# A change to a kernel

A Trainium2 kernel in raw Bass. Each change is traced through the code before it is run; then its result is given, and at the end why.

## The inputs

From the reference program:

~~~python
D_MODEL = 1024
BATCH = 1
SEQ = 512
DEPTH = 1
N_FOURIER_GROUPS = 4
FOURIER_GROUP_DIM = 128
FOURIER_WIDTH = N_FOURIER_GROUPS * FOURIER_GROUP_DIM
DIL_PATTERNS = ((128, 1), (512, 4), (2048, 16))
N_DIL_GROUPS = 3
HEADS_PER_DIL_GROUP = 4
DIL_HEAD_DIM = 64
DIL_HEADS = N_DIL_GROUPS * HEADS_PER_DIL_GROUP
DIL_WIDTH = DIL_HEADS * DIL_HEAD_DIM
DIL_OUT_WIDTH = HEADS_PER_DIL_GROUP * DIL_HEAD_DIM
MEM_LEN = 256
MEM_HEADS = 4
MEM_HEAD_DIM = 128
MEM_WIDTH = MEM_HEADS * MEM_HEAD_DIM
N_BRANCHES = 3
COL_A_END = FOURIER_WIDTH
COL_B_END = COL_A_END + 3 * DIL_WIDTH
COL_C_END = COL_B_END + MEM_WIDTH
COL_TOTAL = COL_C_END + N_BRANCHES * D_MODEL
REL_BUCKETS = 32
REL_MAX_DIST = 1024
PEER_HEADS = 8
PEER_KEYS = 128
PEER_EXPERTS = PEER_KEYS * PEER_KEYS
PEER_QUERY_DIM = 128
PEER_HALF = PEER_QUERY_DIM // 2
PEER_TOPK = 16
PEER_CHUNK = 128
ALPHA = (2.0 * DEPTH) ** 0.25
BETA = (8.0 * DEPTH) ** -0.25
LN_EPS = 1e-5
NEG_INF = -1e30
_drawn_inputs = setup_inputs
def setup_inputs(seed: int = 0) -> dict:
    key = jax.random.key(seed)
    ks = jax.random.split(key, 24)
    f32 = jnp.float32
    def nrm(k, shape, scale):
        return jax.random.normal(k, shape, f32) * scale
    return {
        "x": nrm(ks[0], (BATCH, SEQ, D_MODEL), 1.0),
        "mem": nrm(ks[1], (BATCH, MEM_LEN, D_MODEL), 1.0),
        "rel_bias": nrm(ks[2], (REL_BUCKETS, DIL_HEADS), 0.5),
        "ln0_g": 1.0 + nrm(ks[3], (D_MODEL,), 0.02),
        "ln0_b": nrm(ks[4], (D_MODEL,), 0.02),
        "w_in": nrm(ks[5], (DEPTH, D_MODEL, COL_TOTAL), D_MODEL ** -0.5),
        "b_in": nrm(ks[6], (DEPTH, COL_TOTAL), 0.02),
        "w_a": nrm(ks[7], (DEPTH, FOURIER_WIDTH, D_MODEL), FOURIER_WIDTH ** -0.5),
        "w_b": nrm(ks[8], (DEPTH, DIL_OUT_WIDTH, D_MODEL), DIL_OUT_WIDTH ** -0.5),
        "w_c": nrm(ks[9], (DEPTH, MEM_WIDTH, D_MODEL), MEM_WIDTH ** -0.5),
        "w_mem_kv": nrm(ks[10], (DEPTH, D_MODEL, 2 * MEM_WIDTH), D_MODEL ** -0.5),
        "w_o": nrm(ks[11], (DEPTH, D_MODEL, D_MODEL), BETA * D_MODEL ** -0.5),
        "ln1_g": 1.0 + nrm(ks[12], (DEPTH, D_MODEL), 0.02),
        "ln1_b": nrm(ks[13], (DEPTH, D_MODEL), 0.02),
        "w_pq": nrm(ks[14], (DEPTH, D_MODEL, PEER_HEADS * PEER_QUERY_DIM), D_MODEL ** -0.5),
        "sub_keys1": nrm(ks[15], (DEPTH, PEER_KEYS, PEER_HALF), PEER_HALF ** -0.5),
        "sub_keys2": nrm(ks[16], (DEPTH, PEER_KEYS, PEER_HALF), PEER_HALF ** -0.5),
        "u_tab": nrm(ks[17], (DEPTH, PEER_EXPERTS, D_MODEL), D_MODEL ** -0.5),
        "v_tab": nrm(ks[18], (DEPTH, PEER_EXPERTS, D_MODEL), BETA),
        "ln2_g": 1.0 + nrm(ks[19], (DEPTH, D_MODEL), 0.02),
        "ln2_b": nrm(ks[20], (DEPTH, D_MODEL), 0.02),
    }
def setup_inputs(seed=0):
    import zlib
    import numpy as np
    out = dict(_drawn_inputs(seed))
    spreads = {}
    factors = {'b_in': 3.191, 'ln2_g': 2.836, 'ln2_b': 2.949}
    for name, (base, spread) in spreads.items():
        noise = np.random.default_rng([zlib.crc32(name.encode()), seed]).standard_normal(out[name].shape)
        drawn = base * np.exp(spread * noise) if base else spread * noise
        out[name] = __import__('jax').numpy.asarray(drawn.astype(out[name].dtype))
    for name, factor in factors.items():
        out[name] = (out[name] * factor).astype(out[name].dtype)
    return out
~~~

## The kernel

This version passes the check below. Parts that the changes do not touch are left out, as marked.

~~~python
from contextlib import ExitStack
import math
import numpy as np
import concourse.bass as bass
from concourse import mybir
F32 = mybir.dt.float32
F32R = mybir.dt.float32r
F16 = mybir.dt.float16
U32 = mybir.dt.uint32
I32 = mybir.dt.int32
ALU = mybir.AluOpType
ACT = mybir.ActivationFunctionType
AX = mybir.AxisListType
P = 128
# ... lines 15 to 18 left out
GT = 2
GW = GT * P
DK = D // P
MEM = 256
CHUNK = 256
# ... lines 24 to 28 left out
HD = 64
# ... lines 30 to 35 left out
ALPHA = 2.0 ** 0.25
EPS = 1e-5
RSQRT_GUESS = float(0x5F3759DF)
HEADS = 8
TOPK = 16
KEYS = 128
# ... lines 42 to 44 left out
GATHER = (0, 1)
DENSE = (2, 3)
DN = len(DENSE) * HEADS
GN = len(GATHER) * HEADS
STEPS = DN + GN
ROWS = 5
TAB_RING = 3
KEY_ROWS = KEYS
CHUNKS = 2
CW = KEYS // CHUNKS
BT = 8
BATCHES = GW // BT
LAG = TOPK + 9
PAIRS_IN = GN * TOPK + LAG
TOP_AT = 6
GATE_UP = 2.0 ** 15
# ... lines 61 to 69 stand in the diff
ZA, QK, VV, QC, GA = range(0, 2), range(2, 8), range(8, 11), range(11, 13), range(13, 25)
SPLIT = list(QK) + list(QC)
PAIRS = TILES * DIL_HEADS
BRANCH_ORDER = [(2 * jj + i, b) for jj in range(DK // 2) for b in range(3) for i in range(2)]
BRANCH_AT = {key: n for n, key in enumerate(BRANCH_ORDER)}
SIGS = 4
# ... lines 76 to 83 left out
def x_pairs(c, b):
    return chunk_pairs(c) + X_PAIRS[c] * b // BATCHES
def v_pairs(c, i):
    return x_pairs(c, BATCHES) + V_PAIRS[c] * i // CW
class Units:
    def __init__(self):
        self.index, self.bank, self.reader, self.ordinal, self.before = {}, {}, {}, {}, {}
        self.emptied = {"act": 0, "dve": 0}
        self.owner = [None] * BANKS
        self.turn = 0
    def add(self, key, reader, bank=None, width=1):
        if bank is None:
            bank, self.turn = self.turn, (self.turn + 1) % BANKS
        self.before[key] = {self.owner[b] for b in range(bank, bank + width)} - {None}
        for b in range(bank, bank + width):
            self.owner[b] = key
        self.index[key], self.bank[key], self.reader[key] = len(self.index), bank, reader
        self.emptied[reader] += 1
        self.ordinal[key] = self.emptied[reader]
# ... lines 103 to 114 left out
def query_units(g):
# ... lines 116 to 120 left out
    return out + score_units(g, HEADS - 1)
def tail_units():
    first, second = gate_units(0), gate_units(1)
    return (first + out_units(0) + second[:EARLY_NEXT] + query_units(0) + second[EARLY_NEXT:] + out_units(1)
            + query_units(1))
def dense_units():
    out = []
    for e in range(CW):
# ... lines 129 to 136 stand in the diff
                out.append((("S", (c + 1) * CW + i), "act"))
    return out
def plan():
    u = Units()
# ... lines 141 to 172 left out
    for i in range(PAIRS + 1):
        if i + 1 < PAIRS:
            u.add(("S0", i + 1), "act", bank=2 * ((i + 1) % 2), width=2)
        if i == PAIRS:
            for n, (key, reader) in enumerate(tail[:EARLY_GATES]):
                u.add(key, reader, bank=n)
        if i >= 1:
            u.add(("O", i - 1), "dve", bank=6 + i % 2)
        if i < PAIRS:
            u.add(("T0", i), "act", bank=4)
            u.add(("T1", i), "dve", bank=5)
# ... lines 184 to 195 stand in the diff
def chunk_of(key):
    what, g = key[0:2]
    if what == "h1T":
        return None
# ... lines 200 to 206 left out
def chunk_plan():
# ... lines 208 to 217 left out
    for key, _ in tail_units():
# ... lines 219 to 223 left out
    for i, (key, last) in enumerate(c):
        slot = i % RING if i < late else (i - late) % LATE_RING
        loads[slot] = loads.get(slot, 0) + 1
        out.append((key, last, slot, held.get(slot), 16 * loads[slot]))
        held[slot] = last
    return out, late
def build(nc, x, mem, rel_bias, ln0_g, ln0_b, w_in, b_in, w_a, w_b, w_c, w_mem_kv, w_o,
          ln1_g, ln1_b, w_pq, sub_keys1, sub_keys2, u_tab, v_tab, ln2_g, ln2_b,
# ... lines 232 to 237 stand in the diff
    units, (chunks, late) = plan(), chunk_plan()
    chunk_at = {c[0]: c for c in chunks}
    ctx = ExitStack()
    with ctx:
        def sb(name, shape, dt=F32):
            return ctx.enter_context(nc.sbuf_tensor(name, shape, dt))
        def sem(name):
            return ctx.enter_context(nc.semaphore(name))
# ... lines 246 to 255 left out
        def at(kb, size):
            return arena[:, kb * K:(kb + size) * K]
# ... lines 258 to 264 left out
        part = at(84, 3).rearrange("p (b s) -> p b s", b=2)
        qT = at(61, 3).rearrange("p (b s) -> p b s", b=2)
        scores = [at(170, 16).rearrange("p (s k) -> p s k", s=GN), at(88, 16).rearrange("p (s k) -> p s k", s=DN)]
        u_ring = at(104, 4 * ROWS).rearrange("p (j d) -> p j d", j=ROWS)
        v_ring = at(124, 4 * ROWS).rearrange("p (j d) -> p j d", j=ROWS)
        ut_ring = at(144, 4 * TAB_RING).rearrange("p (j k e) -> p j k e", j=TAB_RING, k=DK)
        vt_ring = at(156, 4 * TAB_RING).rearrange("p (j d) -> p j d", j=TAB_RING)
        acts = at(40, 64).rearrange("p (e t) -> p e t", e=CW)
# ... lines 273 to 281 stand in the diff
        kT = at(138, 4).rearrange("p (t s) -> p t s", t=4)
        vm = at(142, 4).rearrange("p (m n) -> p m n", m=2)
        v_sb = at(94, 12).rearrange("p (r n) -> p r n", r=TILES)
        B0 = DIL_HEADS * TABLES * P
        bias = arena[:, 66 * K:66 * K + B0].rearrange("p (h j m) -> p h j m", h=DIL_HEADS, j=TABLES)
        prob = at(84, 8).rearrange("p (b k) -> p b k", b=2)
        probT = at(178, 8).rearrange("p (b j q) -> p b j q", b=2, j=8)
        zaT = at(66, 8).rearrange("p (g s) -> p g s", g=4)
# ... lines 290 to 298 left out
        h_back = u_ring[:, 0:GT, :]
# ... lines 300 to 303 left out
        early = sb("early", [P, 768 + 256 + 128 + 128 + 12])
# ... lines 305 to 319 left out
        iota_f, iota_u = sb("iota_f", [P, TOPK]), sb("iota_u", [P, TOPK], U32)
        iota_x = sb("iota_x", [P, KEYS, BT], F16)
        e12 = sb("e12", [P, 2, TOPK])
        keys_of = sb("keys_of", [P, 2, DN, TOPK])
        experts = sb("experts", [P, GN, TOPK], U32)
        neg_max = sb("neg_max", [P, STEPS])
        gate, gate_sum = sb("gate", [P, STEPS, TOPK]), sb("gate_sum", [P, STEPS])
# ... lines 327 to 336 stand in the diff
        gain_in, ln2_in = sem("gain_in"), sem("ln2_in")
        onehot_in, mask_in, chan_in, fourier_in = sem("onehot_in"), sem("mask_in"), sem("chan_in"), sem("fourier_in")
        beta_out, beta_copied, bias_in = sem("beta_out"), sem("beta_copied"), sem("bias_in")
        ring_in = [sem(f"ring_in{j}") for j in range(RING)]
        full = sem("psum_full")
        emptied = {"act": sem("act_emptied"), "dve": sem("dve_emptied")}
        consts = sem("consts")
        split_ready = sem("split_ready")
        h0_ready, h1_ready = sem("h0_ready"), sem("h1_ready")
        nm_ready, exp_ready, prob_ready = sem("nm_ready"), sem("exp_ready"), sem("prob_ready")
        dve_step = sem("dve_step")
        u_landed = [sem(f"u_landed{j}") for j in range(ROWS)]
        v_landed = [sem(f"v_landed{j}") for j in range(ROWS)]
        u_used, v_used = sem("u_used"), sem("v_used")
        ut_landed = [sem(f"ut_landed{j}") for j in range(TAB_RING)]
        vt_landed = [sem(f"vt_landed{j}") for j in range(TAB_RING)]
        vt_used = sem("vt_used")
# ... lines 354 to 361 stand in the diff
        def two_banks(key, lo, hi):
            b = units.bank[key]
            return ps[:, b:b + 2, :].rearrange("p a b -> p (a b)")[:, lo:hi]
        def wait_full(eng, key):
            eng.wait_ge(full, units.index[key] + 1)
        def wait_done(eng, key):
            eng.wait_ge(emptied[units.reader[key]], units.ordinal[key])
# ... lines 369 to 388 left out
        def _(sp):
            row = lambda a: a.rearrange("(a n) -> a n", a=1).broadcast_to([P, D])
            sp.dma_start(mem_sb, mem[0].rearrange("(m p) d -> p m d", p=P)).then_inc(mem_in, 16)
            def load(i):
                key, _, slot, before, _ = chunks[i]
                what, n = key[0:2]
                if before is not None:
                    wait_full(sp, before)
                dst = slot01[:, slot] if slot < 2 else slot23[:, slot - 2]
                cols = slice(n * CHUNK, (n + 1) * CHUNK)
# ... lines 399 to 402 left out
            for r in range(TILES):
                sp.dma_start(h[:, r, :], x_rows[r]).then_inc(x_in, 16)
            for i in range(1, 5):
                load(i)
            wait_full(sp, ("beta", 5))
            sp.dma_start(cos_t, c_cos.rearrange("(r p) s -> p r s", p=P)).then_inc(fourier_in, 16)
            sp.dma_start(sin_t, c_sin.rearrange("(r p) s -> p r s", p=P)).then_inc(fourier_in, 16)
            for i in range(5, 8):
                load(i)
            sp.wait_ge(beta_out, 16)
# ... lines 413 to 416 left out
            wait_full(sp, ("z", 2 * QK[-1] + 1))
            sp.wait_ge(beta_copied, 16)
# ... lines 419 to 424 left out
            wait_full(sp, ("Yo", 1, DK - 1, 2))
            def u_table(e):
                if e >= TAB_RING:
                    wait_full(sp, ("S", e - TAB_RING))
                sp.dma_start(ut_ring[:, e % TAB_RING], u_cols[e]).then_inc(ut_landed[e % TAB_RING], 16)
            def v_table(e):
                if e >= TAB_RING:
                    sp.wait_ge(vt_used, e - TAB_RING + 1)
                sp.dma_start(vt_ring[:, e % TAB_RING, :], v_tab[0, e * KEYS:(e + 1) * KEYS, :]
                             ).then_inc(vt_landed[e % TAB_RING], 16)
            for e in range(TAB_RING):
                u_table(e)
            sp.wait_ge(h1_ready, TILES)
            sp.dma_start(h_kept.rearrange("p (r d) -> p r d", r=GT), h[:, GT:TILES, :]).then_inc(h_out, 16)
# ... lines 439 to 452 stand in the diff
            for n, t in enumerate(GATHER):
                sp.wait_ge(out_ready, n + 1)
                sp.dma_start(out_rows[t], h[:, t, :]).then_inc(out_stored, 16)
            for n, t in enumerate(DENSE):
                sp.wait_ge(out_ready, GT + n + 1)
                sp.dma_start(out_rows[t], h_back[:, n, :]).then_inc(out_stored, 16)
            sp.wait_ge(out_stored, 16 * TILES)
        @block.gpsimd
        def _(pool):
# ... lines 462 to 464 left out
            nc.gpsimd.iota(iota_w, [[1, KEYS], [0, BT]], base=0, channel_multiplier=0).then_inc(consts, 1)
# ... lines 466 to 469 left out
            nc.gpsimd.tensor_copy(iota_x[:], iota_w).then_inc(consts, 1)
# ... lines 471 to 477 left out
            pool.dma_start(gains[:, 0, :], row(ln0_g).broadcast_to([P, D])).then_inc(gain_in, 16)
            pool.dma_start(gains[:, 1, :], row(ln0_b).broadcast_to([P, D])).then_inc(gain_in, 16)
            pool.dma_start(chan, c_chan).then_inc(chan_in, 16)
            v_lo = VV[0] * CHUNK
            pool.dma_start(v_bias, row(b_in[0, v_lo:v_lo + 768]).broadcast_to([P, 768])).then_inc(chan_in, 16)
# ... lines 483 to 485 left out
            pool.dma_start(gains[:, 0, :], row(ln1_g[0]).broadcast_to([P, D])).then_inc(gain_in, 16)
            pool.dma_start(gains[:, 1, :], row(ln1_b[0]).broadcast_to([P, D])).then_inc(gain_in, 16)
# ... lines 488 to 511 left out
        def _(pe):
# ... lines 513 to 519 left out
            def mm(dst, lhsT, rhs, start, stop):
                return nc.tensor.matmul(dst, lhsT, rhs, start=start, stop=stop, skip_group_check=True)
            def product(key, dst, pairs):
                begin(key)
                for n, (lhsT, rhs) in enumerate(pairs):
                    last = mm(dst, lhsT, rhs, n == 0, n == len(pairs) - 1)
                last.then_inc(full, 1)
            def transposes(key, srcs):
                begin(key)
                for n, src in enumerate(srcs):
                    last = nc.tensor.transpose(bank(key, n * P, (n + 1) * P), src, ident[:])
                last.then_inc(full, 1)
# ... lines 532 to 570 left out
            for r in range(TILES):
                for gg in range(2):
                    key = ("PQ", r, gg)
                    begin(key)
                    for g in range(2):
                        last = mm(bank(key, g * 256, (g + 1) * 256), zaT[:, 2 * gg + g, r * P:(r + 1) * P], chan,
                                  True, True)
                    last.then_inc(full, 1)
            wait_done(pe, ("PQ", TILES - 1, 1))
            pe.wait_ge(fourier_in, 32)
            for g in range(4):
                key = ("Y", g)
                begin(key)
                for lo, table, part_of in ((0, cos_t, pq[:, :, g, 0:P]), (EVEN, sin_t, pq[:, :, g, P:2 * P])):
                    for r in range(TILES):
                        last = mm(bank(key, lo, lo + table.shape[2]), part_of[:, r, :], table[:, r, :],
                                  r == 0, r == TILES - 1)
                last.then_inc(full, 1)
            def project_split(n):
                pe.wait_ge(split_ready, 2 * (1 + SPLIT.index(n // 2) + 1))
                high, _, low = split_chunk(n // 2)
                cols = slice((n % 2) * P, (n % 2 + 1) * P)
# ... lines 593 to 600 left out
            def raw_scores(i):
# ... lines 602 to 604 left out
                rows = slice(HD * (hd % 2), HD * (hd % 2) + HD)
                toks = slice(r * P, (r + 1) * P)
                mm(two_banks(key, 768, 1024), zT[:, 12 + hd, toks], kT[:, hd, :], True, True)
                mm(two_banks(key, 0, 512), zT[rows, hd // 2, toks], zT[rows, 6 + hd // 2, :], True, True)
                for g in (1, 2):
                    last = mm(two_banks(key, 384 + 128 * g, 512 + 128 * g), zT[rows, 2 * g + hd // 2, toks],
                              zT[rows, 6 + 2 * g + hd // 2, toks], True, True)
                last.then_inc(full, 1)
            def attended(i):
# ... lines 614 to 622 left out
                for m in range(2):
                    last = mm(bank(key, P, 2 * P), vm[:, m, hd * P:(hd + 1) * P], probT[:, i % 2, 6 + m, :],
                              m == 0, m == 1)
                last.then_inc(full, 1)
            def tail_unit(key):
# ... lines 628 to 657 left out
                elif what == "SC":
# ... lines 659 to 661 left out
                    for i, tile in enumerate(score_tiles(g)[half]):
                        r = tile - GROUPS[g][0]
                        last = mm(bank(key, i * 2 * KEYS, (i + 1) * 2 * KEYS), query(g, n)[:, r * P:(r + 1) * P],
                                  KK[:], True, True)
                    last.then_inc(full, 1)
# ... lines 667 to 693 left out
            wait_done(pe, ("O", PAIRS - 1))
            for key, _ in tail[EARLY_GATES:]:
                tail_unit(key)
            def table_dots(e):
# ... lines 698 to 716 stand in the diff
                        last = mm(y_ps[:, r, half * 512:(half + 1) * 512],
                                  acts[:, e % CW, r * P:(r + 1) * P],
                                  vt_ring[:, e % TAB_RING, half * 512:(half + 1) * 512], e == 0, e == KEYS - 1)
                last.then_inc(vt_used, 1)
            for e in range(CW):
                table_dots(e)
# ... lines 723 to 734 stand in the diff
                        table_dots((c + 1) * CW + i)
        @block.scalar
        def _(sca):
            done = emptied["act"]
            def take(key, dst, src, func=ACT.Copy, **kw):
                wait_full(sca, key)
                nc.scalar.activation(dst, src, func, **kw).then_inc(done, 1)
# ... lines 742 to 750 left out
            wait_done(sca, ("bT",))
            wait_done(sca, ("beta", 5))
# ... lines 753 to 760 left out
            def exps(i):
                sca.wait_ge(nm_ready, i + 1)
                if i >= 2:
                    wait_full(sca, ("T1", i - 2))
# ... lines 765 to 767 left out
                nc.scalar.activation(prob[:, i % 2, 768:1024], two_banks(key, 768, 1024), ACT.Exp, scale=SCALE_C,
                                     bias=nm[:, i % 2, 1:2], accum_out=sums[:, i % 2, 1:2]).then_inc(done, 1)
            exps(0)
            for i in range(PAIRS):
                if i + 1 < PAIRS:
                    exps(i + 1)
                if i >= 2:
                    wait_full(sca, ("O", i - 2))
                take(("T0", i), probT[:, i % 2, 0:4, :], quads(bank(("T0", i))))
            def tail_unit(key):
                what, g = key[0:2]
                if what == "G":
                    j, b = key[2:]
                    at_n = BRANCH_AT[j, b]
                    if at_n >= SIGS or g >= 1:
                        wait_done(sca, ("Yo", g - (at_n < SIGS)) + BRANCH_ORDER[at_n - SIGS])
# ... lines 784 to 788 left out
                elif what == "Q":
                    n = key[2]
                    if n >= 2:
                        wait_full(sca, score_units(g, n - 2)[-1][0])
                    elif g >= 1:
                        wait_full(sca, score_units(g - 1, HEADS - 2 + n)[-1][0])
# ... lines 795 to 802 left out
            def gates_of(s):
                sca.wait_ge(best_ready, s + 1)
                nc.scalar.activation(gate[:, s, :], best[:, s, :], ACT.Exp, bias=neg_max[:, s:s + 1],
                                     accum_out=gate_sum[:, s:s + 1]).then_inc(gate_ready, 1)
            def activate(s):
                sca.wait_ge(u_used, (s + 1) * TOPK)
                nc.scalar.activation(act[:, s % 2, :], dots[:, s % 2, :], ACT.Gelu).then_inc(act_ready, 1)
            def after_pairs(lo, hi):
                for p in range(lo, hi):
                    s, k = divmod(p, TOPK)
                    if k == TOPK - 1 and s < GN:
                        activate(s)
                    if k == TOP_AT and s + 2 < GN:
                        gates_of(s + 2)
            def table_acts(e):
# ... lines 818 to 823 stand in the diff
                    tail_unit(key)
                elif key[1] == 1:
                    if n == FIRST_TOPS:
                        for s in range(2):
                            gates_of(s)
                    if n >= FIRST_TOPS + 2:
                        after_pairs(tail_pairs(n - 3), tail_pairs(n - 2))
                    n += 1
            after_pairs(tail_pairs(n - 3), TAIL_PAIRS)
            top_pairs = lambda e: TAIL_PAIRS + min(TOP_PAIRS, e * TOP_PAIRS // 36)
            rest_pairs = lambda e: top_pairs(CW) + REST_PAIRS * max(0, e - 34) // (CW - 34)
            for e in range(CW):
                if e == EXP_AT:
                    sca.wait_ge(logits_ready, 1)
                    nc.scalar.activation(gate[:, GN:STEPS, :], gate[:, GN:STEPS, :], ACT.Exp).then_inc(exps_ready, 1)
                table_acts(e)
# ... lines 840 to 853 stand in the diff
            class Chain:
                def __init__(self, base):
                    self.base, self.n = base, 0
                def value(self):
                    return self.base + self.n
                def add(self, *ins):
                    for x in ins:
                        x.then_inc(dve_step, 1)
                        self.n += 1
                def wait(self):
                    dve.wait_ge(dve_step, self.value())
                def link(self, *ins):
                    self.add(*ins)
                    self.wait()
# ... lines 868 to 902 left out
            nc.vector.tensor_copy(KK[HD:P, P:2 * P], bank(("KK",), 0, P)[HD:P]).then_inc(done, 1)
            dve.wait_ge(mask_in, 16)
            for b in range(6):
# ... lines 906 to 908 left out
                nc.vector.scalar_tensor_tensor(out=beta[:, lo:hi], in0=bank(key, 0, hi - lo)[0:DIL_HEADS],
                                               scalar=1.0 / SCALE_B, in1=mask[:, lo:hi], op0=ALU.mult,
                                               op1=ALU.add).then_inc(done, 1)
            def split(x, high, low):
                c.link(nc.vector.tensor_copy(high, x))
                nc.vector.tensor_tensor(low, x, high.bitcast(F32), ALU.subtract).then_inc(split_ready, 1)
            def split_weights(n):
# ... lines 916 to 919 left out
                high, whole, low = split_chunk(n)
                for i in range(2):
                    rows = slice(4 * i, 4 * i + 4)
# ... lines 923 to 926 left out
            for r in range(TILES):
                for gg in range(2):
                    key = ("PQ", r, gg)
                    wait_full(dve, key)
                    nc.vector.tensor_copy(pq[:, r, 2 * gg:2 * gg + 2, :], bank(key).rearrange("p (g c) -> p g c", g=2)
                                          ).then_inc(done, 1)
            dve.wait_ge(beta_out, 16)
            half = P // 2
            for g in range(4):
# ... lines 936 to 945 left out
                nc.vector.tensor_copy(tile_of(0)[:, 0:P:half], bank(key, ODD, EVEN)).then_inc(done, 1)
# ... lines 947 to 968 left out
            def normalise(i):
# ... lines 970 to 974 left out
                nc.vector.tensor_scalar(prob[:, i % 2, 768:1024], prob[:, i % 2, 768:1024], rinv[:, i % 2, 1:2],
                                        None, ALU.mult).then_inc(prob_ready, 1)
            def take_attended(i):
# ... lines 978 to 980 left out
                rows = slice(HD * (hd % 2), HD * (hd % 2) + HD)
                nc.vector.tensor_copy(attended_of(r)[rows, 4 + hd // 2, :], bank(key, 0, P)[rows])
                nc.vector.tensor_copy(attended_of(r)[:, 6 + hd, :], bank(key, P, 2 * P)).then_inc(done, 1)
# ... lines 984 to 986 left out
            for b in range(3):
                for r in range(TILES):
                    key = ("v", b, r)
                    wait_full(dve, key)
                    nc.vector.tensor_tensor(v_sb[:, r, b * CHUNK:(b + 1) * CHUNK], bank(key, 0, CHUNK),
                                            v_bias[:, b * CHUNK:(b + 1) * CHUNK], ALU.add).then_inc(done, 1)
                if b == 0:
                    normalise(0)
            for i in range(PAIRS + 1):
# ... lines 996 to 1001 left out
                if i < PAIRS:
# ... lines 1003 to 1005 left out
                    nc.vector.tensor_copy(probT[:, i % 2, 4:8, :], quads(bank(("T1", i)))).then_inc(done, 1)
            def tail_unit(key):
                what, g = key[0:2]
                wait_full(dve, key)
                if what == "Yo":
# ... lines 1011 to 1013 left out
                    into, gated = merged[:, j, 0:m], part[:, n % 2, 0:m]
                    if b == 0:
                        nc.vector.tensor_tensor(into, sig[:, n % SIGS, 0:m], bank(key, 0, m), ALU.mult
                                                ).then_inc(done, 1)
                    else:
                        c.link(nc.vector.tensor_tensor(gated, sig[:, n % SIGS, 0:m], bank(key, 0, m), ALU.mult))
                        wait_done(dve, ("Yo", g, j, b - 1))
                        nc.vector.tensor_tensor(into, into, gated, ALU.add).then_inc(done, 1)
                elif what == "WO":
                    n, r = key[2:]
                    tile = GROUPS[g][r]
                    cols = slice(n * CHUNK, (n + 1) * CHUNK)
                    nc.vector.scalar_tensor_tensor(out=h[:, tile, cols], in0=h[:, tile, cols], scalar=ALPHA,
                                                   in1=bank(key, 0, CHUNK), op0=ALU.mult, op1=ALU.add
                                                   ).then_inc(done, 1)
                elif what == "ET":
                    r = key[1]
                    cols = slice(r * P, (r + 1) * P)
# ... lines 1032 to 1039 stand in the diff
                layer_norm(h_tile, list(GROUPS[g]), c, gain_in, 64, h1_ready)
            def top_halves(s):
                if s < GN:
                    wait_done(dve, ("SC", s // HEADS, s % HEADS, s // HEADS))
                else:
                    wait_done(dve, ("SC", 1, s % HEADS, 0))
                half = lambda t, x: t[:, x * KEYS:(x + 1) * KEYS]
                for r in range(2):
                    lo, hi = 8 * r, 8 * r + 8
                    src = score_of(s) if r == 0 else s12b
                    c.link(*[nc.vector.max(v12[:, x, lo:hi], half(src, x)) for x in range(2)])
                    c.add(*[nc.vector.max_index(i12[:, x, lo:hi], v12[:, x, lo:hi], half(src, x)) for x in range(2)])
                    if r == 0:
                        c.add(*[nc.vector.match_replace(half(s12b, x), v12[:, x, lo:hi], half(src, x), LOWEST)
                                for x in range(2)])
                    c.wait()
            def top_pairs(s):
                c.link(nc.vector.tensor_tensor(cand, v12[:, 0, :].unsqueeze(2).broadcast_to([P, TOPK, TOPK]),
                                               v12[:, 1, :].unsqueeze(1).broadcast_to([P, TOPK, TOPK]), ALU.add))
                flat = lambda t: t.rearrange("p a b -> p (a b)")
                for r in range(2):
                    lo, hi = 8 * r, 8 * r + 8
                    src = flat(cand if r == 0 else candb)
                    c.link(nc.vector.max(best[:, s, lo:hi], src))
                    c.add(nc.vector.max_index(pos[:, lo:hi], best[:, s, lo:hi], src))
                    if r == 0:
                        c.add(nc.vector.match_replace(flat(candb), best[:, s, lo:hi], src, LOWEST))
                    c.wait()
                if s < GN:
                    nc.vector.tensor_scalar(neg_max[:, s:s + 1], best[:, s, 0:1], -1.0, None, ALU.mult
                                            ).then_inc(best_ready, 1)
                c.link(nc.vector.tensor_scalar(ab[:, 0, :], pos[:], 4, None, ALU.logical_shift_right),
                       nc.vector.tensor_scalar(ab[:, 1, :], pos[:], TOPK - 1, None, ALU.bitwise_and))
                c.link(nc.vector.tensor_tensor(
                    pick.rearrange("p x k a -> p (x k) a"),
                    ab[:].rearrange("p x k -> p (x k)").unsqueeze(2).broadcast_to([P, 2 * TOPK, TOPK]),
                    iota_f[:].unsqueeze(1).broadcast_to([P, 2 * TOPK, TOPK]), ALU.is_equal))
                c.link(nc.vector.tensor_tensor(
                    pick, pick, i12[:].unsqueeze(2).broadcast_to([P, 2, TOPK, TOPK]), ALU.mult))
                if s >= GN:
                    c.add(nc.vector.tensor_reduce(keys_of[:, :, s - GN, :], pick, AX.X, ALU.add))
                else:
                    c.link(nc.vector.tensor_reduce(e12[:], pick, AX.X, ALU.add))
                    nc.vector.scalar_tensor_tensor(out=experts[:, s, :], in0=e12[:, 0, :], scalar=float(KEYS),
                                                   in1=e12[:, 1, :], op0=ALU.mult, op1=ALU.add
                                                   ).then_inc(expert_ready, 1)
            def logits():
                mine = slice(GN, STEPS)
                c.wait()
                nc.vector.tensor_tensor(gate[:, mine, :], best[:, mine, :],
                                        best[:, mine, 0:1].broadcast_to([P, DN, TOPK]), ALU.subtract
                                        ).then_inc(logits_ready, 1)
            def shares():
                mine = slice(GN, STEPS)
                dve.wait_ge(exps_ready, 1)
                c.link(nc.vector.tensor_reduce(gate_sum[:, mine], gate[:, mine, :], AX.X, ALU.add))
                c.link(nc.vector.reciprocal(gate_inv[:, mine], gate_sum[:, mine]))
# ... lines 1097 to 1119 stand in the diff
                    dve.wait_ge(act_ready, s - 1)
                dve.wait_ge(u_landed[n % ROWS], landed_at(n))
                row = u_ring[:, n % ROWS, :]
                nc.vector.tensor_tensor_reduce(row, row, h[:, GATHER[s // HEADS], :], 1.0, 0.0, ALU.mult, ALU.add,
                                               dots[:, s % 2, k:k + 1]).then_inc(u_used, 1)
# ... lines 1125 to 1131 left out
            def weigh(s, k):
# ... lines 1133 to 1136 left out
                if n % (HEADS * TOPK) == 0:
                    nc.vector.tensor_scalar(y_acc, row, by, None, ALU.mult).then_inc(v_used, 1)
# ... lines 1139 to 1142 left out
            def gathered_norm(i):
                t = GATHER[i]
                dve.wait_ge(v_used, (i + 1) * HEADS * TOPK)
# ... lines 1146 to 1149 left out
            def pairs(lo, hi):
                for p in range(lo, hi):
                    s, k = divmod(p, TOPK)
                    if s < GN:
                        dot(s, k)
                    n = p - LAG
                    if n == 0:
                        wait_full(dve, ("SC", 0, HEADS - 1, 0))
                    if n >= 0:
                        if n % TOPK == 0:
                            coefficient(n // TOPK)
                        weigh(*divmod(n, TOPK))
                    if s + 2 < GN:
                        if k == TOP_AT:
                            top_halves(s + 2)
# ... lines 1165 to 1179 stand in the diff
            first_norm(0)
            for n, key in enumerate([key for key in dve_tail if key[1] == 1]):
                tail_unit(key)
                if FIRST_TOPS - 4 < n <= FIRST_TOPS:
                    half = n - (FIRST_TOPS - 3)
                    (top_pairs if half % 2 else top_halves)(half // 2)
                pairs(tail_pairs(n - 1) if n else 0, tail_pairs(n))
            first_norm(1)
            for i in range(DN):
                top_halves(GN + i)
                top_pairs(GN + i)
                pairs(TAIL_PAIRS + TOP_PAIRS * i // DN, TAIL_PAIRS + TOP_PAIRS * (i + 1) // DN)
            logits()
            at = TAIL_PAIRS + TOP_PAIRS
            pairs(at, chunk_pairs(0))
# ... lines 1195 to 1214 stand in the diff
    n = np.abs(rel)
    nf = np.maximum(n, 1).astype(np.float32)
    large = exact + (np.log(nf / exact) / np.float32(math.log(1024 / exact)) * (half - exact)).astype(np.int32)
    return np.where(rel > 0, half, 0) + np.where(n < exact, n, np.minimum(large, half - 1))
# ... lines 1219 to 1265 left out
~~~

## The check

Each version is built for the chip and then run in the instruction-level simulator with its race detector on. The run must end, and the outputs must be finite and agree with the reference within bounds. A version can fail by a data race, a semaphore race, a deadlock, NaN or inf, wrong values, a read of memory that it has not written, or a refusal by the build. The simulator fills memory that was never written with NaN and refuses most reads of bytes that still belong to an earlier tile.

## Change 1, to the kernel above

~~~diff
--- before.py
+++ after.py
@@ -61,9 +61,12 @@
 ACT_LAG = 2
 YO_PAIRS, TAIL_PAIRS = 36, 40
 TOP_PAIRS = 8
-REST_PAIRS = 42
-X_PAIRS = (4, 4)
-V_PAIRS = (118, PAIRS_IN - TAIL_PAIRS - TOP_PAIRS - REST_PAIRS - sum(X_PAIRS) - 118)
+REST_PAIRS = 34
+X_PAIRS = (4, 0)
+V_PAIRS = (108, PAIRS_IN - TAIL_PAIRS - TOP_PAIRS - REST_PAIRS - sum(X_PAIRS) - 108)
+KEPT = 2 * BT
+GRP = 8
+GATED_LAG = 4
 FIRST_TOPS = 6
 YO_UNITS = 24
 HELD, EXP_AT = 48, 40
@@ -129,8 +132,8 @@
         out.append((("S", e), "act"))
         if e == CW - 4:
             out += [(("ET", r), "dve") for r in range(GT)]
+    out += [(("X", b), "dve") for b in range(BATCHES)]
     for c in range(CHUNKS):
-        out += [(("X", c, b), "dve") for b in range(BATCHES)]
         for i in range(CW):
             out.append((("V", c * CW + i), None))
             if c + 1 < CHUNKS:
@@ -184,12 +187,11 @@
     u.turn = EARLY_GATES
     for key, reader in tail[EARLY_GATES:]:
         u.add(key, reader)
-    u.before["y"] = {u.owner[b] for b in range(2, 6)} - {None}
     for key, reader in dense_units():
         if key[0] == "S":
             u.add(key, reader, bank=key[1] % 2)
         elif key[0] == "X":
-            u.add(key, reader, bank=6 + key[2] % 2)
+            u.add(key, reader, bank=2 + 2 * (key[1] % 3), width=2)
         elif key[0] == "ET":
             u.add(key, reader, bank=6 + key[1])
     return u
@@ -232,6 +234,7 @@
           c_onehot, c_mask, c_chan, c_cos, c_sin, u_cols, out):
     beta_dram = nc.dram_tensor("beta_rows", [DIL_HEADS * TABLES, DELTAS], F32).ap()
     beta_copies = nc.dram_tensor("beta_copies", [DIL_HEADS * TABLES, P, DELTAS], F32).ap()
+    gates_kept = nc.dram_tensor("gates_kept", [GW // KEPT, P, CW, KEPT], F32).ap()
     h_kept = nc.dram_tensor("h_kept", [P, GT * D], F32).ap()
     tile_rows = lambda t: t[0].rearrange("(m r) d -> r m d", r=TILES)
     x_rows, out_rows = tile_rows(x), tile_rows(out)
@@ -273,9 +276,10 @@
         y_acc = hT[:, :, 0:P]
         onehots = arena[:, 8 * K:16 * K].bitcast(F16)
         hot2 = onehots[:, 0:2 * BT * KEYS].rearrange("p (b e t) -> p b e t", b=2, t=BT)
-        hot1 = onehots[:, 2 * BT * KEYS:2 * BT * KEYS + BT * CW].rearrange("p (e t) -> p e t", t=BT)
-        hot_at = 2 * BT * KEYS + BT * CW
-        hotg_0 = onehots[:, hot_at:hot_at + 2 * BT * CW].rearrange("p (i e t) -> p i e t", i=2, t=BT)
+        hotg = [t.rearrange("p (i e t) -> p i e t", i=2, t=BT)
+                for t in (onehots[:, 2 * BT * KEYS:4 * BT * KEYS], vt_ring[:, TAB_RING - 1, :].bitcast(F16))]
+        kept = at(170, 8).rearrange("p (j e t) -> p j e t", j=2, t=KEPT)
+        gates_back = [t.rearrange("p (q e t) -> p q e t", e=GRP, t=KEPT) for t in (at(8, 8), at(170, 8))]
         slot23 = at(162, 16).rearrange("p (s k n) -> p s k n", s=2, k=DK)
         o_1 = at(146, 15).rearrange("p (k s) -> p k s", k=10)
         zT = at(106, 32).rearrange("p (t s) -> p t s", t=16)
@@ -327,10 +331,11 @@
         gate_inv = sb("gate_inv", [P, STEPS])
         dots, act, coef = sb("dots", [P, 2, TOPK]), sb("act", [P, 2, TOPK]), sb("coef", [P, 2, TOPK])
         keyT = sb("keyT", [P, 2, GW], F16)
-        gateT = at(168, 2).bitcast(F16)[:, 0:2 * GW].rearrange("p (i t) -> p i t", i=2)
+        gateT = at(168, 2).bitcast(F16)[:, 0:GW]
         scaled = early[:, 256:512].rearrange("p (i t) -> p i t", i=2)
-        hotg_1 = sb("hotg_1", [P, 2, CW, BT], F16)
-        hotg = [hotg_0, hotg_1[:]]
+        hot1_0 = sb("hot1_0", [P, KEYS, BT], F16)
+        hot1 = [hot1_0[:], early[:, 768:1280].bitcast(F16).rearrange("p (e t) -> p e t", t=BT)]
+        low = at(168, 2)[:, GW:2 * GW]
         ps = ctx.enter_context(nc.psum_tensor("ps", [P, BANKS, 512], F32))
         y_ps = ps[:, 2:6, :].rearrange("p (r a) b -> p r (a b)", r=GT)
         x_in, mem_in, small_in = sem("x_in"), sem("mem_in"), sem("small_in")
@@ -354,8 +359,11 @@
         expert_ready, best_ready, gate_ready = sem("expert_ready"), sem("best_ready"), sem("gate_ready")
         logits_ready, exps_ready = sem("logits_ready"), sem("exps_ready")
         shares_ready, hot_ready = sem("shares_ready"), sem("hot_ready")
+        hot1_ready, low_ready = sem("hot1_ready"), sem("low_ready")
         act_ready = sem("act_ready")
-        h_out, h_in = sem("h_out"), sem("h_in")
+        spilled, gates_out = sem("spilled"), sem("gates_out")
+        gates_landed, regated = [sem(f"gates_landed{j}") for j in range(2)], sem("regated")
+        h_out, h_in, h_scaled = sem("h_out"), sem("h_in"), sem("h_scaled")
         out_ready, out_stored = sem("out_ready"), sem("out_stored")
         def bank(key, lo=0, hi=512):
             return ps[:, units.bank[key], lo:hi]
@@ -439,14 +447,30 @@
             sp.dma_start(gains[:, 0, :], row(ln2_g[0])).then_inc(ln2_in, 16)
             sp.dma_start(gains[:, 1, :], row(ln2_b[0])).then_inc(ln2_in, 16)
             wait_full(sp, ("Q", 1, HEADS - 1))
-            for e in range(TAB_RING):
+            for e in range(TAB_RING - 1):
                 v_table(e)
             for e in range(TAB_RING, CW + TAB_RING):
                 u_table(e)
+            for q in range(GW // KEPT):
+                sp.wait_ge(spilled, (q + 1) * KEPT // BT)
+                sp.dma_start(gates_kept[q], kept[:, q % 2]).then_inc(gates_out, 16)
+            wait_full(sp, ("X", BATCHES - 1))
+            v_table(TAB_RING - 1)
+            def gates_in(j):
+                if j >= 2:
+                    sp.wait_ge(regated, j - 1)
+                sp.dma_start(gates_back[j % 2].rearrange("p q e t -> p q (e t)"),
+                             gates_kept[:, :, j * GRP:(j + 1) * GRP, :].rearrange("q p e t -> p q (e t)")
+                             ).then_inc(gates_landed[j % 2], 16)
+            sp.wait_ge(gates_out, 16 * (GW // KEPT))
             for e in range(TAB_RING, KEYS):
                 v_table(e)
                 if CW + e < KEYS:
                     u_table(CW + e)
+                if e < 2 + TAB_RING:
+                    gates_in(e - TAB_RING)
+                elif e % GRP == GRP - 1 and 2 * GRP < e < CW + 2:
+                    gates_in(e // GRP)
             sp.wait_ge(u_used, GN * TOPK)
             sp.wait_ge(h_out, 16)
             sp.dma_start(h_back, h_kept.rearrange("p (r d) -> p r d", r=GT)).then_inc(h_in, 16)
@@ -698,19 +722,24 @@
                 key = ("S", e)
                 pe.wait_ge(ut_landed[e % TAB_RING], 16 * (e // TAB_RING + 1))
                 product(key, bank(key, 0, GW), [(ut_ring[:, e % TAB_RING, k, :], hT[:, k, GW:2 * GW]) for k in range(DK)])
-            def scatter(c, b):
-                key = ("X", c, b)
-                n = c * BATCHES + b
-                pe.wait_ge(hot_ready, n + 1)
+            def scatter(b):
+                key = ("X", b)
+                pe.wait_ge(hot_ready, b + 1)
+                pe.wait_ge(low_ready, b + 1)
                 begin(key)
+                if b >= 3:
+                    pe.wait_ge(spilled, b - 2)
                 for t in range(BT):
+                    into = ps[:, units.bank[key] + t // 4, t % 4:4 * KEYS:4]
                     for i in range(2):
-                        last = mm(bank(key)[:, t:BT * CW:BT], hot2[:, n % 2, :, t], hotg[n % 2][:, i, :, t],
-                                  i == 0, i == 1)
+                        last = mm(into, hot2[:, b % 2, :, t], hotg[b % 2][:, i, :, t], i == 0, i == 1)
                 last.then_inc(full, 1)
             def table_sums(e):
-                if e % CW == 0:
-                    wait_done(pe, ("X", e // CW, BATCHES - 1))
+                if e == 0:
+                    wait_done(pe, ("X", BATCHES - 1))
+                    pe.wait_ge(spilled, BATCHES)
+                if e >= CW and e % GRP == 0:
+                    pe.wait_ge(regated, (e - CW) // GRP + 1)
                 pe.wait_ge(vt_landed[e % TAB_RING], 16 * (e // TAB_RING + 1))
                 for r in range(GT):
                     for half in range(2):
@@ -723,12 +752,9 @@
                 if e == CW - 4:
                     for r in range(GT):
                         tail_unit(("ET", r))
+            for b in range(BATCHES):
+                scatter(b)
             for c in range(CHUNKS):
-                for b in range(BATCHES):
-                    scatter(c, b)
-                if c == 0:
-                    for key in sorted(units.before["y"], key=lambda k: units.index[k]):
-                        wait_done(pe, key)
                 for i in range(CW):
                     table_sums(c * CW + i)
                     if c + 1 < CHUNKS:
@@ -818,6 +844,23 @@
                 if e >= CW:
                     sca.wait_ge(vt_used, e - CW + 1)
                 take(("S", e), acts[:, e % CW, :], bank(("S", e), 0, GW), ACT.Gelu)
+            def low_parts(b):
+                if b >= 2:
+                    wait_full(sca, ("X", b - 2))
+                sca.wait_ge(hot1_ready, b + 1)
+                for t in range(BT):
+                    last = nc.scalar.activation(hotg[b % 2][:, 1, :, t], hot1[b % 2][:, :, t], ACT.Copy,
+                                                scale=low[:, b * BT + t:b * BT + t + 1])
+                last.then_inc(low_ready, 1)
+            def spill(b):
+                key, (q, i) = ("X", b), divmod(b, KEPT // BT)
+                wait_full(sca, key)
+                if q >= 2:
+                    sca.wait_ge(gates_out, 16 * (q - 1))
+                bk = units.bank[key]
+                nc.scalar.activation(kept[:, q % 2, :, i * BT:(i + 1) * BT].rearrange("p e (k t) -> p k e t", k=2),
+                                     ps[:, bk:bk + 2, 4 * CW:8 * CW].rearrange("p k (e t) -> p k e t", t=4),
+                                     ACT.Copy).then_inc(spilled, 1)
             tail, n = tail_units(), 0
             for key, reader in tail:
                 if reader == "act":
@@ -840,14 +883,20 @@
                 after_pairs(top_pairs(e), top_pairs(e + 1))
                 after_pairs(rest_pairs(e), rest_pairs(e + 1))
             after_pairs(rest_pairs(CW), chunk_pairs(0))
+            low_parts(0)
+            for b in range(BATCHES):
+                if b + 1 < BATCHES:
+                    low_parts(b + 1)
+                spill(b)
+                after_pairs(x_pairs(0, b), x_pairs(0, b + 1))
             for c in range(CHUNKS):
-                for b in range(BATCHES):
-                    after_pairs(x_pairs(c, b), x_pairs(c, b + 1))
                 for i in range(CW):
                     if c + 1 < CHUNKS:
                         table_acts((c + 1) * CW + i)
                     after_pairs(v_pairs(c, max(0, i - ACT_LAG)), v_pairs(c, max(0, i + 1 - ACT_LAG)))
                 after_pairs(v_pairs(c, CW - ACT_LAG), v_pairs(c, CW))
+            sca.wait_ge(h_in, 16)
+            nc.scalar.activation(h_back, h_back, ACT.Copy, scale=ALPHA).then_inc(h_scaled, 1)
         @block.vector
         def _(dve):
             done = emptied["dve"]
@@ -1032,8 +1081,8 @@
                     for x in range(2):
                         nc.vector.tensor_copy(keyT[:, x, cols], bank(key, x * P, (x + 1) * P))
                     c.link(nc.vector.tensor_scalar(scaled[:, r, :], bank(key, 2 * P, 3 * P), GATE_UP, None, ALU.mult))
-                    c.link(nc.vector.tensor_copy(gateT[:, 0, cols], scaled[:, r, :]))
-                    nc.vector.tensor_tensor(gateT[:, 1, cols], scaled[:, r, :], gateT[:, 0, cols], ALU.subtract
+                    c.link(nc.vector.tensor_copy(gateT[:, cols], scaled[:, r, :]))
+                    nc.vector.tensor_tensor(low[:, cols], scaled[:, r, :], gateT[:, cols], ALU.subtract
                                             ).then_inc(done, 1)
             def first_norm(g):
                 wait_done(dve, ("WO", g, 3, len(GROUPS[g]) - 1))
@@ -1097,23 +1146,20 @@
                 nc.vector.tensor_tensor(gate[:, mine, :], gate[:, mine, :],
                                         gate_inv[:, mine].unsqueeze(2).broadcast_to([P, DN, TOPK]), ALU.mult
                                         ).then_inc(shares_ready, 1)
-            def one_hots(k, b):
-                n = k * BATCHES + b
-                if n >= 2:
-                    wait_full(dve, ("X", (n - 2) // BATCHES, (n - 2) % BATCHES))
-                elif n == 0:
+            def one_hots(b):
+                if b >= 2:
+                    wait_full(dve, ("X", b - 2))
+                elif b == 0:
                     wait_done(dve, ("ET", GT - 1))
                     dve.wait_ge(h_out, 16)
-                if n >= 1:
-                    dve.wait_ge(hot_ready, n)
+                if b >= 2:
+                    dve.wait_ge(low_ready, b - 1)
                 toks = slice(b * BT, (b + 1) * BT)
-                rows = slice(k * CW, (k + 1) * CW)
-                wide = lambda t, m: t[:, toks].unsqueeze(1).broadcast_to([P, m, BT])
-                c.link(nc.vector.tensor_tensor(hot1, iota_x[:, rows, :], wide(keyT[:, 0, :], CW), ALU.is_equal))
-                nc.vector.tensor_tensor(hot2[:, n % 2], iota_x[:], wide(keyT[:, 1, :], KEYS), ALU.is_equal)
-                nc.vector.tensor_tensor(
-                    hotg[n % 2], hot1.unsqueeze(1).broadcast_to([P, 2, CW, BT]),
-                    gateT[:, :, toks].unsqueeze(2).broadcast_to([P, 2, CW, BT]), ALU.mult).then_inc(hot_ready, 1)
+                wide = lambda t: t[:, toks].unsqueeze(1).broadcast_to([P, KEYS, BT])
+                nc.vector.tensor_tensor(hot1[b % 2], iota_x[:], wide(keyT[:, 0, :]), ALU.is_equal).then_inc(hot1_ready, 1)
+                nc.vector.tensor_tensor(hot2[:, b % 2], iota_x[:], wide(keyT[:, 1, :]), ALU.is_equal)
+                dve.wait_ge(hot1_ready, b + 1)
+                nc.vector.tensor_tensor(hotg[b % 2][:, 0], hot1[b % 2], wide(gateT), ALU.mult).then_inc(hot_ready, 1)
             def dot(s, k):
                 n = s * TOPK + k
                 if k == 0 and s >= 2:
@@ -1165,15 +1211,20 @@
                             top_pairs(s + 2)
                     if n + 1 == HEADS * TOPK:
                         gathered_norm(0)
-            def take_spread(k, b):
-                key = ("X", k, b)
+            def take_spread(b):
+                key = ("X", b)
                 wait_full(dve, key)
                 if b == 0:
-                    wait_done(dve, ("S", k * CW + CW - 1))
-                mine = acts[:, :, b * BT:(b + 1) * BT]
-                nc.vector.scalar_tensor_tensor(out=mine, in0=bank(key).rearrange("p (e t) -> p e t", t=BT),
-                                               scalar=1.0 / GATE_UP, in1=mine, op0=ALU.mult, op1=ALU.mult
-                                        ).then_inc(done, 1)
+                    wait_done(dve, ("S", CW - 1))
+                mine = acts[:, :, b * BT:(b + 1) * BT].rearrange("p e (k t) -> p k e t", k=2)
+                bk = units.bank[key]
+                nc.vector.tensor_tensor(mine, ps[:, bk:bk + 2, 0:4 * CW].rearrange("p k (e t) -> p k e t", t=4),
+                                        mine, ALU.mult).then_inc(done, 1)
+            def regate(j):
+                wait_done(dve, ("S", CW + (j + 1) * GRP - 1))
+                dve.wait_ge(gates_landed[j % 2], 16 * (j // 2 + 1))
+                mine = acts[:, j * GRP:(j + 1) * GRP, :].rearrange("p e (q t) -> p q e t", t=KEPT)
+                nc.vector.tensor_tensor(mine, mine, gates_back[j % 2], ALU.mult).then_inc(regated, 1)
             dve_tail = [key for key, reader in tail_units() if reader == "dve"]
             for key in [key for key in dve_tail if key[1] == 0]:
                 tail_unit(key)
@@ -1195,20 +1246,24 @@
             shares()
             for r in range(GT):
                 tail_unit(("ET", r))
-            for k in range(CHUNKS):
-                one_hots(k, 0)
-                for b in range(BATCHES):
-                    if b + 1 < BATCHES:
-                        one_hots(k, b + 1)
-                    take_spread(k, b)
-                    pairs(x_pairs(k, b), x_pairs(k, b + 1))
-                pairs(v_pairs(k, 0), v_pairs(k, CW))
+            one_hots(0)
+            for b in range(BATCHES):
+                if b + 1 < BATCHES:
+                    one_hots(b + 1)
+                take_spread(b)
+                pairs(x_pairs(0, b), x_pairs(0, b + 1))
+            for i in range(CW + GATED_LAG):
+                if i < CW:
+                    pairs(v_pairs(0, i), v_pairs(0, i + 1))
+                if i >= GRP - 1 + GATED_LAG and (i - GATED_LAG) % GRP == GRP - 1:
+                    regate((i - GATED_LAG) // GRP)
+            pairs(v_pairs(1, 0), v_pairs(1, CW))
             gathered_norm(1)
             dve.wait_ge(vt_used, KEYS)
-            dve.wait_ge(h_in, 16)
+            dve.wait_ge(h_scaled, 1)
             for r in range(GT):
-                c.link(nc.vector.scalar_tensor_tensor(out=h_back[:, r, :], in0=h_back[:, r, :], scalar=ALPHA,
-                                                      in1=y_ps[:, r, :], op0=ALU.mult, op1=ALU.add))
+                c.link(nc.vector.scalar_tensor_tensor(out=h_back[:, r, :], in0=y_ps[:, r, :], scalar=1.0 / GATE_UP,
+                                                      in1=h_back[:, r, :], op0=ALU.mult, op1=ALU.add))
             layer_norm(lambda r: h_back[:, r - GT, :], list(DENSE), c, ln2_in, 32, out_ready)
 def t5_bucket(rel):
     half, exact = BUCKETS // 2, BUCKETS // 4
~~~

### Trace

1. The diff, in order.
 - Constants: `REST_PAIRS` 42 to 34, `X_PAIRS` (4, 0), `V_PAIRS` 108 and a remainder; `KEPT` = 16, `GRP` = 8, `GATED_LAG` = 4.
 - Units: one set of 32 `X` units, two banks wide, at bank 2, 4 or 6; `u.before["y"]` removed.
 - DRAM: `gates_kept` [16, P, 64, 16].
 - Arena: `hotg` in onehots and v ring slot 2, `kept` at 170, `gates_back` at 8 and at 170, `low` at 168, second `hot1` in `early`.
 - Semaphores: `hot1_ready`, `low_ready`, `spilled`, `gates_out`, `gates_landed`, `regated`, `h_scaled`.
 - sync: 16 stores of `kept`, 8 loads `gates_in`, v slot 2 loaded late.
 - tensor: `scatter(b)` over 128 keys; `table_sums` waits on `spilled` and `regated`.
 - scalar: `low_parts`, `spill`, final scaling of `h_back`.
 - vector: `low` kept in F32, new `one_hots`, `take_spread`, `regate`; final sum scales `y_ps` by 1/GATE_UP.

2. Sizes. `scores[0]` is `at(170, 16)` with GN = 16 slots of 2·KEYS = 256 floats, so K = 256 floats and each slot is 1 KiB. `kept` is 2·64·16 = 2048 floats, exactly 8 KiB. `gates_back` is 8·16·16 = 2048 floats, matching its view. The onehots area has 4096 halves: `hot2` 0..2047, `hotg[0]` 2048..4095. A v slot has 1024 floats = 2048 halves, which fits `hotg[1]`. `early[:, 768:1280]` gives 1024 halves = 128·8 inside 1292 columns; its earlier users are partly left out. `gateT` takes floats 0..127 of `at(168, 2)` and `low` floats 256..511, so they are disjoint.

3. Does anything write v slot 2 while `hotg[1]` lives there? The first loads are now e = 0, 1. `v_table(2)` follows `wait_full(sp, ("X", BATCHES - 1))`, after every matmul read. That wait closes it.

4. One-hot reuse. `one_hots(b)` waits `X(b-2)` full, which frees `hot2[b%2]` and `hotg[b%2][:,0]`, and `low_ready >= b-1`, meaning `low_parts(b-2)` has finished reading `hot1[b%2]`. `low_parts(b)` waits `X(b-2)` and `hot1_ready >= b+1`. The activations of one engine raise `low_ready` on the last one; the Trainium skill calls ScalarE's queue strict FIFO. First trip b = 0 and last b = 31 both hold. No cycle: `X(b)` needs `spilled >= b-2`, that is `spill(b-3)`, which ScalarE issues before `low_parts(b)`.

5. PSUM layout. `X(b)` writes `bank + t//4`, columns t%4 : 512 : 4, so key e sits at 4e + t%4. Columns 0..255 are e < 64, read by `take_spread`; columns 256..511 are e ≥ 64, read by `spill`. The product pair i = 0, 1 of each column is finished before the next column set starts, so clearing written bits destroys no open sum. Values agree with the split.

6. Who orders the two readers of one bank?
 - VectorE: `wait_full(dve, key)`, then reads `ps[:, bk:bk + 2, 0:4 * CW]`.
 - ScalarE: `wait_full(sca, key)`, then reads `ps[:, bk:bk + 2, 4 * CW:8 * CW]`.
 For b = 0 both touch banks 2 and 3 on all partitions. Neither waits for the other: `take_spread` never waits on `spilled`, and `spill` never waits on the vector `emptied`. The Trainium skill's PSUM page says a ScalarE read with a VectorE read in one bank and quadrant raises a collision, disjoint columns included. This pair is unordered on all 32 batches. Whether two reads overlap in time depends on the schedule.

7. The next question is whether `kept` at 170..178 is free. It covers eight of the 16 slots of `scores[0]`, the gathered scores. VectorE reads them in `top_halves(s)`, s < 16: s = 0, 1 in the tail, then `top_halves(s + 2)` at pair p = 16s + 6. Score 6 is read at p = 70, score 7 at p = 86.
 The pair counts: `TAIL_PAIRS` + `TOP_PAIRS` + `REST_PAIRS` = 40 + 8 + 34 = 82, which is `rest_pairs(CW)`. The body of `chunk_pairs` is left out, but the sum in `V_PAIRS` gives it the same 82 for c = 0. `x_pairs(0, 32)` = 82 + 4 = 86, and the range excludes 86. So the X phase ends with p = 85, and score 7 is unread. With 42 the old start was 90, past p = 86.

8. Which slot holds score 7? `score_of` is left out. With one slot per step, the GN shape allows 16 scores, and only seven (0..6) have been read while eight slots are overwritten; some unread score is hit whatever the order. In the natural order score 7 is at 177..178, the last quarter of `kept[:, 1]` (174..178), e = 48..63.

9. Following the writes: b = 2, 3 give q = 1, the first write of that half; b = 30, 31 give q = 15, the last. VectorE reads score 7 at p = 86, in `pairs(v_pairs(0, 0), v_pairs(0, 1))` = 86..86, after `take_spread(31)`. What has it waited for? `X(31)` full implies `spilled >= 29`, so spills 0..28. `spill(30)` and `spill(31)` wait only for their `X` units and are unordered with this read. ScalarE's `after_pairs` over 82..85 meets neither k = 15 nor k = 6, so no gate or activation semaphore adds an order.

10. The load `gates_in(1)` writes all of 170..178 at e = 4, after `vt_used >= 2` and `gates_out`. Both come from PE and DMA work that waits on take and spill counts, never on the pair at p = 86. That write also races the score read. Independently, score 7 has already been replaced by gates at b = 2, 3, so the selection of that head would be wrong as well.

11. Remaining places. `regate(j)` waits `S` up to CW + 8j + 7 and the landing count; `gates_in(j)` for j ≥ 2 waits `regated >= j-1`, matching the two buffers; e = 23, 31, .., 63 give j = 2..7, so all eight load. `table_sums(64)` waits `regated >= 1`. VectorE reaches `regate(0)` after pairs i = 0..11, with no dependence on sum 64 or later. For the final sum, `h_scaled` follows `h_in`, and both terms carry their scale once. These close.

12. Weighing. The score region is overwritten by ordered spills and then by unordered spills 30, 31 and a DMA, against the VectorE read at p = 86; the missing order exists on every schedule. Earlier still, the two unordered readers of each `X` bank can collide. The wrong head selection would be the later visible result. The forecast is a data race.

Verdict before the run: it fails with a data race (chance of passing: 6 in 100).

### Result

The version failed with a data race.

~~~text
PsumBankConflict: PSUM bank conflict (core 0): DVE READ(ps) and the earlier Activation READ(ps) both use PSUM bank 2, partitions 0-31, and nothing orders them: the earlier instruction is Activation instruction #279 and engine DVE is only synchronized with Activation instructions through #270.
Prior Instruction I-8491 : ACT Activation wait:S[psum_full]>=363 out=[dt.float32@arena_set+43520:[[47616, 128], [4, 2], [16, 64], [1, 4]]] in=[dt.float32@ps_set+1280:[[4096, 128], [512, 2], [1, 256]], 0, 1, 0] func=ActivationFunctionType.Copy  update:S[spilled]++1
Current Instruction I-11244 : DVE TensorTensor wait:S[act_emptied]>=233 out=[dt.float32@arena_set+10240:[[47616, 128], [4, 2], [256, 64], [1, 4]]] in=[dt.float32@ps_set+1024:[[4096, 128], [512, 2], [1, 256]], dt.float32@arena_set+10240:[[47616, 128], [4, 2], [256, 64], [1, 4]]] op=AluOpType.mult  update:S[dve_emptied]++1
~~~

## Trying a fix

Step 6 names the fault: DVE I-11244 is `take_spread(0)`, Activation I-8491 (#279) is `spill(0)`, unordered on bank 2 (synchronized through #270). `spill` must wait for the spread. Steps 7-10's score overlap and the `gates_out` count shared by two stores in flight are mended too.

~~~diff
--- before.py
+++ after.py
@@ -62,5 +62,5 @@
 YO_PAIRS, TAIL_PAIRS = 36, 40
 TOP_PAIRS = 8
-REST_PAIRS = 34
+REST_PAIRS = 42
 X_PAIRS = (4, 0)
 V_PAIRS = (108, PAIRS_IN - TAIL_PAIRS - TOP_PAIRS - REST_PAIRS - sum(X_PAIRS) - 108)
@@ -362,5 +362,5 @@
         hot1_ready, low_ready = sem("hot1_ready"), sem("low_ready")
         act_ready = sem("act_ready")
-        spilled, gates_out = sem("spilled"), sem("gates_out")
+        spilled, gates_out = sem("spilled"), [sem(f"gates_out{j}") for j in range(2)]
         gates_landed, regated = [sem(f"gates_landed{j}") for j in range(2)], sem("regated")
         h_out, h_in, h_scaled = sem("h_out"), sem("h_in"), sem("h_scaled")
@@ -454,5 +454,5 @@
             for q in range(GW // KEPT):
                 sp.wait_ge(spilled, (q + 1) * KEPT // BT)
-                sp.dma_start(gates_kept[q], kept[:, q % 2]).then_inc(gates_out, 16)
+                sp.dma_start(gates_kept[q], kept[:, q % 2]).then_inc(gates_out[q % 2], 16)
             wait_full(sp, ("X", BATCHES - 1))
             v_table(TAB_RING - 1)
@@ -463,5 +463,6 @@
                              gates_kept[:, :, j * GRP:(j + 1) * GRP, :].rearrange("q p e t -> p q (e t)")
                              ).then_inc(gates_landed[j % 2], 16)
-            sp.wait_ge(gates_out, 16 * (GW // KEPT))
+            for j in range(2):
+                sp.wait_ge(gates_out[j], 16 * (GW // KEPT // 2))
             for e in range(TAB_RING, KEYS):
                 v_table(e)
@@ -856,6 +857,7 @@
                 key, (q, i) = ("X", b), divmod(b, KEPT // BT)
                 wait_full(sca, key)
+                wait_done(sca, key)
                 if q >= 2:
-                    sca.wait_ge(gates_out, 16 * (q - 1))
+                    sca.wait_ge(gates_out[q % 2], 16 * (q // 2))
                 bk = units.bank[key]
                 nc.scalar.activation(kept[:, q % 2, :, i * BT:(i + 1) * BT].rearrange("p e (k t) -> p k e t", k=2),
~~~

Each spill now follows its spread. `take_spread(b)` needs only `low_ready >= b` and `spilled >= b - 2`, both issued earlier by ScalarE, so no cycle. X starts at pair 90, after score 7 at 86; slots 8 to 15 likely lie above `kept`. Each half's stores have their own count, 8 times 16 in all. One more semaphore is used. The risks are the omitted users of `early` and the omitted `score_of`; passing is more likely than not. Chance of passing: 77 in 100.

The patched version passed the check.

The run confirms the patched version as a whole, not each hunk alone; it was not run on a chip. The patch cures the fault: `wait_done(sca, key)` orders each pair of reads. It gives up their overlap, and 42 takes back one retimed constant.

The forecast's "needs only `low_ready >= b`" is false: `scatter(b)` waits for `b + 1`, and b = 0 also needs `S(CW - 1)`. No cycle follows. "likely lie above `kept`" guesses at `score_of`, left out.

## Why change 1 failed

The deciding rule is the bank and partition rule of the Trainium skill's PSUM page: two engines in one bank and quadrant collide, reads against reads and disjoint columns included. On a chip the page gives error 1004 and wrong data when the reads overlap. The kernel before the change had only VectorE reading its `X` units.

The trace in hindsight. The forecast of a data race was right, and step 6 decided it. Steps 7 to 10 add a second fault, the unread score 7 under `kept`; they rest on `score_of` and `chunk_pairs`, which are left out, and the failing run does not test it. Step 9 is false where it says that `spill(30)` and `spill(31)` wait only for their `X` units: with q = 15 each also waits for `gates_out >= 224`, which does not order it against the score read. The patched version starts the X phase at pair 90, past p = 86. Steps 1 and 10 touch `gates_out`, but no step tested `gates_out >= 16 * (q - 1)` against two stores in flight.

To carry over. When a change lets a second engine read a PSUM bank in the same 32-partition quadrant, check that one reader is ordered after the other's completion, even where the columns are disjoint, and check any shared DMA semaphore whose partial counts from two transfers can meet a wait.
